# Two adaptively modulated transformer blocks with pooling, several attentions and feed-forward layers

A Trainium2 kernel in Tile, and a series of changes to it. Each change is traced through the code, then its result is given.

The kernel keeps the residual in eight tiles `self.x[k]` and runs most weight matmuls as three TensorE products over high and low F32R parts, with `Slabs` loading weights into `raw` and splitting them into `whi` and `wlo`. The modulation vectors in `mod[0]` and `mod[1]` are built a column at a time: beyond groups 0 and 1 of `mod[0]`, which `qkv` forms, `ada_run` loads a block, forms a dot product with `self.c`, and after eight blocks adds the bias `b_ada0` or `b_ada1` to the whole group. `weave` interleaves Python generators while the kernel is traced: it always advances the one with the smallest share, which is the sum of its yielded costs divided by its weight. Dependencies between tiles follow this traced order, so a read traced before a write sees the older contents. In block 1 three generators are woven: attention in `main`, pooling and its output projection in `fill`, and 24 blocks of `ada_run` that begin after a delay of `ADA0`.

## The inputs

The reference program's inputs, by name, type and shape:

~~~text
x: float32 [1, 512, 1024]
c: float32 [1, 1024]
w_ada: float32 [1, 1024, 6144]
b_ada: float32 [1, 6144]
norm1_g: float32 [1, 1024]
w_in: float32 [1, 1024, 1280]
q_norm_g: float32 [1, 64]
k_norm_g: float32 [1, 64]
w_pool: float32 [1, 4, 128, 128]
pool_scale: float32 [1, 512]
w_out: float32 [1, 1024, 1024]
norm2_g: float32 [1, 1024]
w_up: float32 [1, 1024, 5632]
conv_w: float32 [1, 3, 5632]
conv_b: float32 [1, 5632]
w_down: float32 [1, 2816, 1024]
c_2: float32 [1, 1024]
w_ada_2: float32 [1, 1024, 6144]
b_ada_2: float32 [1, 6144]
g_pre_mix_2: float32 [1, 1024]
w_in_2: float32 [1, 1024, 5704]
w_up_a_2: float32 [1, 512, 1024]
w_up_b_2: float32 [1, 512, 1024]
w_out_2: float32 [1, 1024, 1024]
g_post_mix_2: float32 [1, 1024]
g_pre_ffn_2: float32 [1, 1024]
w_ff1_2: float32 [1, 1024, 4096]
w_ff2_2: float32 [1, 4096, 1024]
g_post_ffn_2: float32 [1, 1024]
~~~

## The kernel

This version passes the check below. Parts that the changes do not touch are left out, as marked.

~~~python
import math
import numpy as np
import concourse.bass as bass
import concourse.tile as tile
from concourse import mybir
F32 = mybir.dt.float32
F32R = mybir.dt.float32r
AF = mybir.ActivationFunctionType
ALU = mybir.AluOpType
AX = mybir.AxisListType
T = 512
D = 1024
KC = 8
NTB = 4
EPS = 1e-6
NEG = -1.0e30
FAR = -3.0e38
GONE = -3.4e38
SET_SIGMOID = 2
SET_LN_EXP = 6
FF1_PIECES = ((0, 8), (8, 6), (14, 4), (18, 4))
FF2_PIECES = ((0, 8), (8, 8), (16, 8), (24, 4), (28, 4))
P1 = set()
POOL_LO = {("up", 1), ("w_up", 0), ("w_up", 1), ("qkb", 0), ("qkb", 1), ("ff1", 0), ("ff1", 1), ("w_down", 3, 1), ("wo2", 3), ("wo2", 2)}
TURN=1
TT=3
ATT_A=30000
LAG_A=2
LAG_1=3
ATT_B=24500
TOPK=45000
HEAD=12000
ADA0=9000
KP=400
ADAP={1,4,7}
ADAT=36000
MT=78800
PTM=4
UP={0}
ALL = slice(0, T)
HALVES = (slice(0, T // 2), slice(T // 2, T))
POOL_WINDOWS = (2, 4, 8, 16)
def weave(*gens):
    live = [[0.0, i, g, float(tot)] for i, (g, tot) in enumerate(gens)]
    while live:
        live.sort(key=lambda e: (e[0], e[1]))
        e = live[0]
        try:
            e[0] += next(e[2]) / e[3]
        except StopIteration:
            live.remove(e)
def slab_cols(n):
    return 256 if n > 4 else 512
def ff_plan(pieces):
    plan, done = [], 0
    end = sum(pieces[-1])
    for p, (j0, n) in enumerate(pieces):
        stop = end if p + 2 >= len(pieces) else j0 + n + 2
        plan += [("up", j) for j in range(done, stop)] + [("down", p)]
        done = stop
    return plan
def take(g, n):
    for _ in range(n):
        for c in g:
            yield c
            break
def late(g, cost):
    yield cost
    yield from g
def drain(g):
    for _ in g:
        pass
class Slabs:
# ... lines 74 to 82 left out
    def add(self, key, src, k, c):
        self.todo.append((key, src, k, c))
    def load_to(self, n):
        K = self.K
        while self.nload < min(n, len(self.todo), self.cap):
            key, src, k, c = self.todo[self.nload]
            raw = K.wraw.tile([128, 2048], F32, name="raw", tag="raw")
            K.nc.sync.dma_start(raw[:, :k * c], src)
            self.raw[self.nload] = raw
            if key[0] == "up":
                self.rawt[self.nload] = raw
            self.nload += 1
    def split_to(self, q):
        K, P = self.K, self.parts
        q = min(q, P * len(self.todo))
        while self.nsplit < q:
# ... lines 99 to 102 left out
            if p == 0:
# ... lines 104 to 109 left out
                else:
                    hi = K.whl.tile([128, 2048], F32R, name="whi", tag="whi")
                    lo = K.whl.tile([128, 2048], F32R, name="wlo", tag="wlo")
# ... lines 113 to 123 left out
    def get(self, key):
        i = self.nget
        assert self.todo[i][0] == key, (self.todo[i][0], key)
        self.split_to(self.parts * (i + 1))
        self.nget += 1
        self.cur = i
        del self.hl[i]
        return self.chunks.pop(i)
    def raw_of(self, key):
        i = self.nget
        assert self.todo[i][0] == key
        self.load_to(i + 1)
        return self.rawt[i]
    def tick(self, frac):
        self.split_to(int(self.parts * (self.cur + self.lead + frac) + 1e-6))
class Kern:
    def __init__(self, tc, io):
        self.tc, self.nc, self.io = tc, tc.nc, io
        self._lo = 0
        self.lo_cycle = ("v",)
    def lo_eng(self, i, key):
        if key in POOL_LO or key in P1:
            return self.nc.gpsimd
        return self.nc.vector if self.lo_cycle[i % len(self.lo_cycle)] == "v" else self.nc.gpsimd
    def act_load(self, idx):
        nc = self.nc
        ins = mybir.InstLoadActFuncSet(name=nc.get_next_instruction_name(), act_func_set_id=idx, ins=[], outs=[])
        nc.scalar.add_instruction(ins)
        return nc.cur_bb.bb.instructions
    def behind(self, ins, first):
        self.tc.add_manual_dep(ins, first.name,
                               mybir.DependencyInfo(mybir.DependencyClass.NoSync, mybir.DependencyReason.DATA),
                               reason="in turn")
    def table(self, idx=None):
# ... lines 158 to 160 left out
        users = [i for i in traced[n0:] if getattr(i, "func", None) in (AF.Exp, AF.Ln, AF.Sigmoid, AF.Abs)]
        if last is not None:
            for i in users:
                self.behind(i, last)
# ... lines 165 to 167 left out
        for i in users:
            self.behind(load, i)
        if not users:
            self.behind(load, [i for i in traced if i.engine == load.engine][-2])
        self.loaded = (len(nc.cur_bb.bb.instructions), load)
    def bank(self, tag, dt=F32):
        t = self.ps.tile([128, 512], dt, name="ps" + tag, tag=tag, bufs={"a": 3, "b": 3, "c": 2}[tag])
        return t
    def mm3(self, ps, lh, ll, rh, rl, start, stop, **kw):
        mm = self.nc.tensor.matmul
        mm(ps, lh, rh, start=start, stop=False, **kw)
        mm(ps, lh, rl, start=False, stop=False, **kw)
        mm(ps, ll, rh, start=False, stop=stop, **kw)
    def setup(self, ctx):
        tc, nc, io = self.tc, self.nc, self.io
        enter = ctx.enter_context
        self.const = enter(tc.tile_pool(name="const", bufs=1))
        self.main = enter(tc.tile_pool(name="main", bufs=1))
        self.wraw = enter(tc.tile_pool(name="wraw", bufs=3))
        self.whl = enter(tc.tile_pool(name="whl", bufs=2))
        self.tmp = enter(tc.tile_pool(name="tmp", bufs=2))
        self.ps = enter(tc.tile_pool(name="ps", bufs=1, space=bass.MemoryType.PSUM))
        main, const = self.main, self.const
        cols = const.tile([128, io["cols"].shape[1]], F32, name="cols")
# ... lines 192 to 197 left out
        self.x = [main.tile([128, T], F32, name=f"x{k}") for k in range(KC)]
        ones = const.tile([128, 128], F32, name="ones")
        nc.gpsimd.memset(ones, 1.0)
        self.ones = ones
        identr = const.tile([128, 128], F32R, name="identr")
# ... lines 203 to 206 left out
        nones = self.tmp.tile([128, 128], F32, name="nones", tag="ht")
        nc.gpsimd.memset(nones, -1.0)
        nonesr = const.tile([128, 128], F32R, name="nonesr")
        nc.gpsimd.tensor_copy(nonesr, nones)
        self.nones = nonesr
        ntri = const.tile([128, 128], F32R, name="ntri")
# ... lines 213 to 215 left out
        cmask = const.tile([128, 128], F32, name="cmask")
# ... lines 217 to 220 left out
        smask = const.tile([128, 384], F32R, name="smask")
        zero = self.tmp.tile([128, 384], F32, name="zero", tag="ht")
# ... lines 223 to 226 left out
        self.eps = const.tile([128, 1], F32, name="eps")
        nc.gpsimd.memset(self.eps, EPS)
        self.HH = main.tile([128, KC, T], F32R, name="HH")
        self.HL = main.tile([128, KC, T], F32R, name="HL")
        self.hh = [self.HH[:, k] for k in range(KC)]
        self.hl = [self.HL[:, k] for k in range(KC)]
        self.mod = [const.tile([128, 48], F32, name=f"mod{b}") for b in range(2)]
    def ada_vec(self, which):
        nc = self.nc
        c = self.adap.tile([128, D], F32, name="c", tag="c", bufs=1)
        sg = self.adap.tile([128, D], F32, name="sg", tag="ada", bufs=3)
        nc.sync.dma_start(c, self.io["c"][which].to_broadcast([128, D]))
        nc.scalar.activation(sg, c, AF.Sigmoid)
        nc.vector.tensor_tensor(c, c, sg, op=ALU.mult)
        self.c = c
    def ada_load(self, which, block):
        a = self.adap.tile([128, D], F32, name="ada", tag="ada", bufs=3)
        self.nc.sync.dma_start(a, self.io["w_ada"][which][block])
        return a
    def ada_dot(self, which, a, col):
        nc = self.nc
        nc.vector.scalar_tensor_tensor(a, a, 1.0, self.c, op0=ALU.mult, op1=ALU.mult,
                                       accum_out=self.mod[which][:, col:col + 1])
    def in_turn(self):
        traced = self.nc.cur_bb.bb.instructions
        ins = traced[-1]
        for i in reversed(traced[self.loaded[0]:-1]):
            if i.engine == ins.engine:
                self.behind(ins, i)
                return
    def ada_run(self, which, groups, after):
        nc = self.nc
        todo = [g * KC + m for g in groups for m in range(KC)]
        q = [self.ada_load(which, b) for b in todo[:2]]
        for i, b in enumerate(todo):
            if i + 2 < len(todo):
                q.append(self.ada_load(which, todo[i + 2]))
            a = q.pop(0)
            if which == 0 and i % 8 in ADAP:
                nc.gpsimd.tensor_tensor(a, a, self.c, op=ALU.mult)
                nc.scalar.activation(a, a, AF.Copy, accum_out=self.mod[which][:, b:b + 1])
            else:
                self.ada_dot(which, a, b)
                self.in_turn()
            if b % KC == KC - 1:
                g = b // KC
                sl = slice(g * KC, (g + 1) * KC)
                md = self.mod[which][:, sl]
                nc.vector.tensor_tensor(md, md, self.col[f"b_ada{which}"][:, sl], op=ALU.add)
                if g in after:
                    after[g]()
            yield 1100
    def gain(self, which, g, gname, name, plus_one=True):
        t = self.const.tile([128, KC], F32, name=name)
        self.nc.vector.scalar_tensor_tensor(t, self.mod[which][:, g * KC:(g + 1) * KC],
                                            1.0 if plus_one else 0.0, self.col[gname],
                                            op0=ALU.add, op1=ALU.mult)
        return t
    def stat_add(self, k, src, ts=ALL):
# ... lines 286 to 290 left out
        sq = self.tmp.tile([128, T], F32, name="sq", tag="sq")[:, :ts.stop - ts.start]
# ... lines 292 to 294 left out
    def stat_tiles(self, pool):
        self.acc = [pool.tile([128, T], F32, name=f"acc{i}") for i in range(2)]
        self.rstd = pool.tile([128, T], F32, name="rstd")
    def stat_sum(self, ts=ALL):
        st = self.bank("c")[:, :ts.stop - ts.start]
        for i in range(2):
            self.nc.tensor.matmul(st, self.ones, self.acc[i][:, ts], start=i == 0, stop=i == 1)
        return st
    def stat_end(self, ts=ALL):
        return self.rstd_of(self.stat_sum(ts), ts=ts)
    def rsqrt(self, r, u, t, between=None, src=None):
# ... lines 306 to 310 left out
        nc.scalar.activation(r, r, AF.Exp, scale=-0.5)
        if between is not None:
            between()
        nc.vector.tensor_tensor(t, r, r, op=ALU.mult)
        nc.vector.scalar_tensor_tensor(t, t, -0.5, u, op0=ALU.mult, op1=ALU.mult)
        nc.vector.scalar_tensor_tensor(r, t, 1.5, r, op0=ALU.add, op1=ALU.mult)
    def rstd_of(self, st, between=None, ts=ALL):
        nc = self.nc
        n = ts.stop - ts.start
        r = self.rstd[:, ts]
        u = self.tmp.tile([128, T], F32, name="var", tag="ht")[:, :n]
        t = self.tmp.tile([128, T], F32, name="nwt", tag="ht")[:, :n]
        nc.vector.tensor_scalar(u, st, 1.0 / D, EPS, op0=ALU.mult, op1=ALU.add)
        self.rsqrt(r, u, t, between, st)
        return r
    def h_chunk(self, k, rstd, gs, sh, between=None, ts=ALL):
        nc = self.nc
        t = self.tmp.tile([128, T], F32, name="ht", tag="ht")[:, :ts.stop - ts.start]
        nc.vector.scalar_tensor_tensor(t, self.x[k][:, ts], gs, rstd, op0=ALU.mult, op1=ALU.mult)
        hi, lo = self.hh[k][:, ts], self.hl[k][:, ts]
        nc.scalar.activation(hi, t, AF.Identity, bias=sh)
        if between is not None:
            between()
        nc.vector.scalar_tensor_tensor(lo, t, sh, hi.bitcast(F32), op0=ALU.add, op1=ALU.subtract)
        return self.hh[k], self.hl[k]
    def block(self, ps, w, c0, act, ks, width=128):
        wh, wl = w
        n = len(ks)
        for i, (kw, ka) in enumerate(ks):
            ah, al = act[ka]
            self.mm3(ps, wh[kw][:, c0:c0 + width], wl[kw][:, c0:c0 + width], ah, al, i == 0, i == n - 1)
            yield 650
    def halves(self, ws, act, ks, use, then):
        def mm(m, ps, ts, i):
            (wh, wl), c0 = ws[m]
            kw, ka = ks[i]
            ah, al = act[ka]
            self.mm3(ps, wh[kw][:, c0:c0 + 128], wl[kw][:, c0:c0 + 128], ah[:, ts], al[:, ts],
                     m % 2 == 0 and i == 0, i == len(ks) - 1, skip_group_check=True)
        for ts in HALVES:
            for m0 in range(0, KC, 4):
# ... lines 352 to 359 left out
                for m in range(4):
                    if not outer:
                        for i in range(len(ks)):
                            mm(m0 + m, ps[m], ts, i)
# ... lines 364 to 368 left out
    def qkv(self, pool):
        nc, io = self.nc, self.io
        gs = self.const.tile([128, KC], F32, name="gs1")
        sh = self.const.tile([128, KC], F32, name="sh1")
        b1 = self.const.tile([128, KC], F32, name="b1")
        self.wp = pool.tile([128, 4, 128], F32, name="wpr")
        self.band = pool.tile([128, 4, 160], F32, name="band")
        self.rq = pool.tile([128, 2, NTB, 64], F32, name="rq")
        self.rk = pool.tile([128, 2, NTB, 2, 64], F32, name="rk")
        gq = pool.tile([128, 2, 2, 64], F32, name="gqk", tag="pe", bufs=4)
        places = ((self.adap, "ada", 3), (pool, "pT", 2), (pool, "qT", 2), (self.adap, "ada", 3),
                  (pool, "pT", 2), (pool, "qT", 2), (self.adap, "ada", 3))
        ada, raw, whl = {}, {}, {}
        def load(i):
            k = i % KC
            po, tag, bufs = places[i % 7]
            ada[i] = po.tile([128, D], F32, name="sada", tag=tag, bufs=bufs)
# ... lines 386 to 399 left out
            if i < KC:
                nc.sync.dma_start(self.x[k], io["x"][k])
                if k % 2 == 0:
                    t = (pool.tile([128, 2048], F32, name="wq", tag=("pu", "kT")[k // 2]) if k < 4 else
                         self.wraw.tile([128, 2048], F32, name="raw", tag="raw"))
                    raw[k], raw[k + 1] = t[:, :768], t[:, 768:1536]
                nc.sync.dma_start(raw[k], io["w_qkv"][k])
        def split(k):
            if k % 2 == 0:
                t = [self.whl.tile([128, 2048], F32R, name="w" + n, tag="w" + n) for n in ("hi", "lo")]
                whl[k], whl[k + 1] = [[u[:, c:c + 768] for u in t] for c in (0, 768)]
            hi, lo = whl[k]
            nc.scalar.copy(hi, raw[k])
            (nc.gpsimd if k else nc.vector).tensor_tensor(lo, raw[k], hi.bitcast(F32), op=ALU.subtract)
# ... lines 414 to 419 left out
        acc = pool.tile([128, T], F32, name="acc", tag="pe", bufs=4)
        self.brow = pool.tile([128, 768], F32, name="brow")
        self.rs1 = self.const.tile([128, NTB], F32, name="rs1")
        def prod(k):
            hi, lo = self.h[k]
            rh, rl = whl[k]
            for tb in range(NTB):
# ... lines 427 to 429 left out
                self.mm3(kv[tb // 2][:, (tb % 2) * 256:(tb % 2) * 256 + 256], hi[:, ts], lo[:, ts],
                         rh[:, 512:], rl[:, 512:], start=k == 0 and tb % 2 == 0, stop=k == KC - 1,
                         skip_group_check=True)
        for k in range(KC):
            load(k + 6)
            kk = slice(k, k + 1)
            self.ada_dot(0, ada.pop(k), KC + k)
            nc.vector.scalar_tensor_tensor(gs[:, kk], self.mod[0][:, KC + k:KC + k + 1], b1[:, kk],
                                           self.col["norm1_g"][:, kk], op0=ALU.add, op1=ALU.mult)
# ... lines 439 to 443 left out
            sq = self.tmp.tile([128, T], F32, name="sq", tag="sq") if k else acc
# ... lines 445 to 451 left out
        for tb in range(NTB):
            nc.tensor.matmul(st[:, tb:tb + 1], acc[:, tb * 128:(tb + 1) * 128], self.ones[:, :1], start=True,
                             stop=True)
        prod(KC - 1)
        rows = self.brow, pool.tile([128, 768], F32, name="brow1", tag="hst", bufs=2)
        def shift(k):
            if k < 2:
                load(k + 14)
            kk = slice(k, k + 1)
            self.ada_dot(0, ada.pop(KC + k), k)
            nc.vector.tensor_tensor(sh[:, kk], self.mod[0][:, kk], self.col["b_ada0"][:, kk], op=ALU.add)
            if k == 0:
# ... lines 464 to 468 left out
            else:
                t = pool.tile([128, 768], F32, name="brow2", tag="hst", bufs=2)
# ... lines 471 to 473 left out
        su = self.tmp.tile([128, 2, NTB], F32, name="su1", tag="ht")
# ... lines 475 to 491 left out
    def add_rows(self):
        nc = self.nc
        ps = [self.bank("c") for _ in range(2)]
        nc.tensor.matmul(ps[1][:, :256], self.ones, self.brow[:, 512:], start=True, stop=True)
        nc.tensor.matmul(ps[0], self.ones, self.brow[:, :512], start=True, stop=True)
        for x, c in ((self.kf, 0), (self.v1, 128)):
            nc.vector.tensor_tensor(x, x, ps[1][:, None, c:c + 128].to_broadcast([128, NTB, 128]), op=ALU.add)
        nc.scalar.copy(self.brow[:, :512], ps[0])
# ... lines 500 to 508 left out
    def head_norm_rope(self, pool, x, cos, sin, eng):
        nc = self.nc
        sq = self.tmp.tile([128, T], F32, name="hsq", tag="sq")
        sv = sq.rearrange("p (a b) -> p a b", b=64)
        nc.scalar.activation(sv, x, AF.Square)
        ss = pool.tile([128, 8], F32, name="hss", tag="hss", bufs=2)
        su = pool.tile([128, 2, 8], F32, name="hsu", tag="hsu", bufs=2)
# ... lines 516 to 527 left out
    def k_prep(self, pool):
# ... lines 529 to 534 left out
        st = [pool.tile([128, 8, 2, 64], F32R, name="hst", tag="hst", bufs=2) for _ in range(2)]
# ... lines 536 to 548 left out
    def q_prep(self, pool, tb):
# ... lines 550 to 557 left out
        st = pool.tile([128, 8, 2, 64], F32R, name="hst", tag="hst", bufs=2)
        nc.scalar.copy(st[:, :, 0], qf)
        nc.vector.tensor_tensor(st[:, :, 1], qf, st[:, :, 0].bitcast(F32), op=ALU.subtract)
        qT = self.qT[tb] = pool.tile([128, 8, 128], F32R, name="qT", tag="qT", bufs=2)
# ... lines 562 to 568 left out
    def u_pool(self, pool):
        nc, io = self.nc, self.io
        wp, band = self.wp, self.band
        u = pool.tile([128, NTB, 512], F32, name="pu", tag="pu")
        ur = pool.tile([128, T], F32, name="ur", tag="pe", bufs=4)
        for s in range(2):
            raw = self.W.raw_of(("up", s))
            wh, wl = self.W.get(("up", s))
            for half in range(2):
                ps = self.bank("a")
                for i in range(2):
                    ts = slice((2 * half + i) * 128, (2 * half + i + 1) * 128)
                    for k in range(KC):
                        hh, hl = self.h[k]
                        self.mm3(ps[:, i * 256:(i + 1) * 256], hh[:, ts], hl[:, ts], wh[k], wl[k],
                                 i == 0 and k == 0, k == KC - 1, skip_group_check=True)
                        if k % 2:
                            yield 650
# ... lines 587 to 598 left out
        ps = self.bank("a")
        nc.tensor.matmul(ps, self.ones, ur, start=True, stop=True)
        nc.scalar.copy(ur, ps)
        for tb in range(NTB):
# ... lines 603 to 606 left out
        for g in range(4):
            lo, hi = POOL_WINDOWS[g] // 2 - 1, POOL_WINDOWS[g] // 2
            ps = self.bank("a")
            for tb in range(NTB):
# ... lines 611 to 617 left out
                for a, b, c in cuts:
                    nc.tensor.matmul(ps[:, a:b], u[:, tb, g * 128:(g + 1) * 128], band[:, g, c:c + b - a],
                                     start=a == 0, stop=tb == 3, skip_group_check=True)
                yield 300
            pm = self.tmp.tile([128, T], F32, name="pm", tag="ht")
            nc.scalar.copy(pm, ps)
            if last is not None:
                self.pool_out(wp, *last)
                yield 850
# ... lines 627 to 629 left out
    def pool_out(self, wp, g, pm):
        nc = self.nc
        ps = self.bank("a")
        nc.tensor.matmul(ps, wp[:, g], pm, start=True, stop=True)
        hi, lo = self.hh[4 + g], self.hl[4 + g]
        scale = self.col["pool_scale"][:, g:g + 1]
        nc.scalar.activation(hi, ps, AF.Copy, scale=scale)
        nc.vector.scalar_tensor_tensor(lo, ps, scale, hi.bitcast(F32), op0=ALU.mult, op1=ALU.subtract)
    def soft_a(self, pool, lhsT, rhs, W, Wn, mask, scale):
# ... lines 639 to 642 left out
        e = pool.tile([128, T], F32, name="pe", tag="pe", bufs=4)
        st = pool.tile([128, 4], F32, name="pst", tag="pst", bufs=6)
        if mask is None:
            nc.vector.tensor_reduce(st[:, 1:2], ps[:, :W], axis=AX.X, op=ALU.max, negate=True)
            if scale != 1.0:
                nc.vector.tensor_scalar(st[:, 1:2], st[:, 1:2], scale, None, op0=ALU.mult)
# ... lines 649 to 657 left out
    def soft_n(self, e, st, W):
        nc = self.nc
        nc.vector.reciprocal(st[:, 3:4], st[:, 2:3])
        nc.gpsimd.tensor_scalar(e[:, :W], e[:, :W], st[:, 3:4], 1.0, op0=ALU.mult, op1=ALU.mult)
    def soft_b(self, e, W, pT, hh):
# ... lines 663 to 668 left out
        self.alt = getattr(self, "alt", 0) + 1
        if self.alt % PTM if self.alt < 33 else self.alt % 2:
            nc.scalar.copy(dst, ps[:, :W])
        else:
            nc.vector.tensor_copy(dst, ps[:, :W])
    def soft_c(self, out, pT, first, nb, vs):
        nc = self.nc
        for j in range(nb):
            for hh in range(2):
                nc.tensor.matmul(out[64 * hh:64 * hh + 64], vs(j, hh), pT[:, hh, j],
                                 start=first and j == 0, stop=j == nb - 1,
                                 tile_position=(0, 64 * hh), skip_group_check=True)
    def soft_units(self, pool, units, arrive, q, k, v, out, causal, mask, scale, done, lag=2):
        st, pTs = {}, {}
        for i in range(len(units) + lag + 1):
            if 0 < i <= len(units):
                self.soft_n(*st[i - 1][0], st[i - 1][1])
            if i < len(units):
                qb, p, hh = units[i]
                yield from arrive(i)
                W = 128 * (qb + 1) if causal else T
# ... lines 690 to 693 left out
            if 0 <= j < len(units):
                qb, p, hh = units[j]
                (e, s), W = st.pop(j)
                if hh == 0:
                    pTs[qb, p] = pool.tile([128, 2, NTB, 128], F32, name="pT", tag="pT", bufs=2)
# ... lines 699 to 708 left out
    def att1(self, pp, sp):
# ... lines 710 to 712 left out
        def arrive(i):
            if i % 8 == 0:
                if i == 0:
                    yield from self.q_prep(pp, 0)
                if i < 24:
                    yield from self.q_prep(pp, i // 8 + 1)
                self.prepped = i // 8
        def out(qb, p):
            if p == 0:
                banks[qb] = self.bank("b")
            return banks[qb][:, p * 128:(p + 1) * 128], p == 0
# ... lines 724 to 732 left out
        yield from self.soft_units(
            sp, units, arrive, lambda qb, p, hh: self.qT[qb][:, 2 * p + hh],
            lambda p, hh: (self.kT[:, p // 2, 0], self.kT[:, p // 2, 1]),
            lambda p, j, hh: self.v1[:, j, 64 * (p // 2):64 * (p // 2) + 64], out, False, None, 1.0, done, LAG_1)
    def w_out1(self, name, act):
        nc = self.nc
        for s in range(2):
            w = self.W.get((name, s))
            for b in range(4):
                m = s * 4 + b
                ps = self.bank("b")
                for c in self.block(ps, w, b * 128, act, [(k, k) for k in range(4)]):
                    yield c
                self.W.tick((b + 1) / 4)
                nc.vector.scalar_tensor_tensor(self.x[m], ps, self.mod[0][:, 2 * KC + m:2 * KC + m + 1],
                                               self.x[m], op0=ALU.mult, op1=ALU.add)
    def w_out1_end(self, act, then):
        nc = self.nc
        w = [self.W.get(("wo_att", s)) for s in range(2)]
        def use(m, ps, ts):
            x = self.x[m][:, ts]
            nc.vector.scalar_tensor_tensor(x, ps, self.mod[0][:, 2 * KC + m:2 * KC + m + 1], x,
                                           op0=ALU.mult, op1=ALU.add)
            self.stat_add(m, x, ts)
        yield from self.halves([(w[m // 4], m % 4 * 128) for m in range(KC)], act, [(k, k) for k in range(4)],
                               use, then)
    def norm_to_h(self, gs, sh, ts=ALL):
        rstd = self.stat_end(ts)
        for k in range(KC):
            self.h[k] = self.h_chunk(k, rstd, gs[:, k:k + 1], sh[:, k:k + 1], ts=ts)
    def first_blocks(self, keys):
        ws = [self.W.get(k) for k in keys]
        ps = [self.bank(t) for t in "aaab"]
        for ts in HALVES:
            for b in range(4):
                wh, wl = ws[b // 2]
                c0 = b % 2 * 128
                for k in range(KC):
                    ah, al = self.h[k]
                    self.mm3(ps[b][:, ts], wh[k][:, c0:c0 + 128], wl[k][:, c0:c0 + 128], ah[:, ts], al[:, ts],
                             ts.start == 0 and k == 0, k == KC - 1, skip_group_check=True)
                if ts.start and b > 1:
                    self.W.tick((b - 1) / 2)
        return ps
    def ff1_up(self, pool, j):
# ... lines 778 to 782 left out
        for b in range(2):
# ... lines 784 to 792 left out
            u = pool.tile([128, T], F32, name=f"u{b}", tag=f"u{b}", bufs=2)
# ... lines 794 to 799 left out
            if b == 0:
                sg = pool.tile([128, T], F32, name="sg", tag="sg", bufs=2)
# ... lines 802 to 806 left out
    def new_act(self, pool, j, t, ts=ALL, dst=None):
        nc = self.nc
        if dst is None:
            dst = (pool.tile([128, T], F32R, name="gh", tag="gh", bufs=11),
                   pool.tile([128, T], F32R, name="gl", tag="gl", bufs=11))
# ... lines 812 to 815 left out
    def down(self, name, p, j0, n, use, then):
        c = slab_cols(n)
        if then is not None:
            w = [self.W.get((name, p, s)) for s in range(D // c)]
            yield from self.halves([(w[m * 128 // c], m * 128 % c) for m in range(KC)], self.act,
# ... lines 821 to 831 left out
    def ff1_down(self, p, j0, n, last):
        nc = self.nc
        def use(m, ps, ts):
            x = self.x[m][:, ts]
            nc.vector.scalar_tensor_tensor(x, ps, self.mod[0][:, 5 * KC + m:5 * KC + m + 1], x,
                                           op0=ALU.mult, op1=ALU.add)
            if last:
                self.stat_add(m, x, ts)
# ... lines 840 to 843 left out
        for j in range(j0, j0 + n):
            del self.act[j]
    def ff_order(self, pieces, up, down):
        for kind, i in ff_plan(pieces):
            if kind == "up":
                yield from up(i)
            else:
                yield from down(i, *pieces[i], i + 1 == len(pieces))
    def block1(self, ctx):
# ... lines 853 to 855 left out
        with ExitStack() as es:
            self.adap = es.enter_context(tc.tile_pool(name="adap", bufs=1))
            with tc.tile_pool(name="b1", bufs=1) as pool:
                self.qf = pool.tile([128, NTB, T], F32, name="qf")
                self.kf = pool.tile([128, NTB, 128], F32, name="kf")
                self.v1 = pool.tile([128, NTB, 128], F32, name="v1")
                self.qT = {}
                with tc.manual_schedule():
                    self.lo_cycle = ("p",)
                    self.W.cap = 0
                    self.qkv(pool)
                    self.W.cap = 10 ** 6
                    self.lo_cycle = ("v",)
                self.loaded = (len(nc.cur_bb.bb.instructions), self.lnexp)
                self.kT = pool.tile([128, 2, 2, T], F32R, name="kT", tag="kT")
                self.sh2 = self.mod[0][:, 3 * KC:4 * KC]
                self.mixed = -1
                mix = {k: (self.hh[k], self.hl[k]) for k in range(KC)}
                def g2():
                    self.gs2 = self.gain(0, 4, "norm2_g", "gs2")
                ada = self.ada_run(0, (2, 4, 3, 5), {4: g2})
                end = self.w_out1_end(mix, lambda ts: self.norm_to_h(self.gs2, self.sh2, ts))
                def main():
                    yield HEAD
                    self.add_rows()
                    yield from self.k_prep(pool)
                    yield from self.att1(pool, pool)
                def fill():
                    yield from self.u_pool(pool)
                    yield from self.w_out1("wo_pool", {k: mix[4 + k] for k in range(4)})
                    self.acc, self.rstd = [self.qf[:, i] for i in range(2)], self.qf[:, 2]
                    yield from take(end, 32)
                    assert self.mixed >= 2 and self.prepped == 3
                weave((main(), MT), (fill(), 29000 + 20800 + 10400), (late(take(ada, 24), ADA0), ADAT))
                drain(end)
            self.up0 = self.first_blocks([("w_up", j) for j in range(2)])
            self.table(SET_SIGMOID)
            self.shA = self.mod[1][:, :KC]
            with tc.tile_pool(name="ff1", bufs=1) as pool:
                self.stat_tiles(pool)
                def ada2():
                    yield from ada
                    self.ada_vec(1)
                    def g1():
                        self.gsA = self.gain(1, 1, "g_pre_mix", "gsA")
                    def g2():
                        self.gpA = self.gain(1, 2, "g_post_mix", "gpA", False)
                    def g4():
                        self.gsB = self.gain(1, 4, "g_pre_ffn", "gsB")
                    def g5():
                        self.gpB = self.gain(1, 5, "g_post_ffn", "gpB", False)
                    yield from self.ada_run(1, range(6), {1: g1, 2: g2, 4: g4, 5: g5})
                weave((self.ff_order(FF1_PIECES, lambda j: self.ff1_up(pool, j), self.ff1_down),
                       528 * 650), (ada2(), 64 * 1100))
    def slot(self, tag, dt=F32):
        return self.po.tile([128, T], dt, name=tag, tag=tag)
    def rope16(self, pool, x, n, cs, sn):
        nc = self.nc
        u = pool.tile([128, 4, 16], F32, name="ru", tag="ru", bufs=1)
        nc.gpsimd.tensor_tensor(u[:, :n, :8], x[:, :, 8:16], sn[:, :, :8], op=ALU.mult)
        nc.gpsimd.tensor_tensor(u[:, :n, 8:], x[:, :, :8], sn[:, :, 8:], op=ALU.mult)
        nc.gpsimd.tensor_tensor(x[:, :, :16], x[:, :, :16], cs, op=ALU.mult)
        nc.gpsimd.tensor_tensor(x[:, :, :16], x[:, :, :16], u[:, :n], op=ALU.add)
    def rope_tb(self, tb, n):
        return [self.rope2[:, f, tb][:, None].to_broadcast([128, n, 16]) for f in range(2)]
    def idx_k(self, pool):
# ... lines 922 to 928 left out
        kw = self.tmp.tile([128, T], F32, name="kw", tag="ht")
# ... lines 930 to 934 left out
        kf = self.tmp.tile([128, NTB, 64], F32, name="kf", tag="ht")
        self.wis = pool.tile([128, NTB, 8], F32, name="wis")
# ... lines 937 to 953 left out
    def idx_q(self, pool, s):
# ... lines 955 to 957 left out
        for tb in (1, 2, 3):
# ... lines 959 to 968 left out
            qf = self.tmp.tile([128, 4, 64], F32, name="qf", tag="ht")
# ... lines 970 to 978 left out
    def idx_scores(self, pool, s, qb, st):
        nc = self.nc
        qT = pool.tile([128, 4, 128], F32R, name="qiT", tag="qiT", bufs=2)
# ... lines 982 to 989 left out
        W = 128 * (qb + 1)
        m = self.mask[qb]
        for i in range(4):
# ... lines 993 to 996 left out
            r = self.tmp.tile([128, T], F32, name="rel", tag="sq")
# ... lines 998 to 1008 left out
    def topk(self, pool):
        nc = self.nc
        for qb in (1, 2, 3):
            while self.scored < qb:
                yield 100
            m = self.mask[qb]
            for r in range(16):
                m8 = pool.tile([128, 8], F32, name="m8", tag="m8", bufs=4)
# ... lines 1017 to 1020 left out
    def proj_v(self, key, dst):
        nc = self.nc
        wh, wl = self.W.get(key)
        for g in range(2):
            ps = self.bank("b")
            for i in range(2):
                tb = 2 * g + i
                ts = slice(tb * 128, (tb + 1) * 128)
                for k in range(KC):
                    hh, hl = self.h[k]
                    self.mm3(ps[:, i * 256:(i + 1) * 256], hh[:, ts], hl[:, ts], wh[k], wl[k],
                             i == 0 and k == 0, k == KC - 1, skip_group_check=True)
                    if k % 2:
                        yield 650
# ... lines 1035 to 1037 left out
    def stacks(self, pool):
        return [pool.tile([128, 2, T], F32R, name=n, tag=n, bufs=2) for n in ("sq", "skA", "skB")]
# ... lines 1040 to 1068 left out
    def att_b(self, pool, p, fill):
        nc = self.nc
        while ("b", p) not in self.st:
            yield next(fill)
        S, kA, kB = self.st[("b", p)]
# ... lines 1074 to 1077 left out
        for hh in range(2):
            z = [self.bank("a") for _ in range(3)]
            for j, bk, c0, n in geo:
                for i, kk in enumerate((kA, kB)):
                    nc.tensor.matmul(z[bk][:, c0:c0 + n], kk[:, hh, j * 128:(j + 1) * 128], S[:, hh, T - n:],
                                     start=i == 0 and j < 3, stop=False, skip_group_check=True)
                nc.tensor.matmul(z[bk][:, c0:c0 + 256], self.identr,
                                 self.smask[:, :256] if j == 3 else self.smask[:, 128:],
                                 start=False, stop=True, skip_group_check=True)
            if hh:
                self.zdone = p
            yield 1200
            a = [pool.tile([128, wid[bk]], F32, name=f"at{hh}{bk}", tag=f"at{hh}{bk}") for bk in range(3)]
            sp = []
            for bk in range(3):
# ... lines 1093 to 1097 left out
                hi = pool.tile([128, wid[bk]], F32R, name=f"sh{bk}", tag=f"sh{bk}")
                lo = pool.tile([128, wid[bk]], F32R, name=f"sl{bk}", tag=f"sl{bk}")
# ... lines 1100 to 1103 left out
            for j, bk, c0, n in geo:
                for j2, b2, c2, n2 in geo[j:]:
                    lt = self.ntri if j2 == j else self.nones
                    nn = min(n, n2)
                    for i in range(2):
                        nc.tensor.matmul(z[bk][:, c0 + n - nn:c0 + n], lt, sp[b2][i][:, c2 + n2 - nn:c2 + n2],
                                         start=False, stop=j2 == 3 and i == 1, skip_group_check=True)
                    yield 300
            for bk in range(3):
# ... lines 1113 to 1115 left out
            at[hh] = a
        while self.nv <= p // 2:
            yield next(fill)
        out = self.bank("c")
        vv = self.vv[p // 2]
        for j, bk, c0, n in geo:
            o = c0 + (128 if j == 3 else 0)
            for hh in range(2):
                h = 2 * (p % 2) + hh
                nc.tensor.matmul(out[64 * hh:64 * hh + 64, 128 * j:], vv[:, j, h * 64:h * 64 + 64],
                                 at[hh][bk][:, o:c0 + n], start=j == 0, stop=j == 3,
                                 tile_position=(0, 64 * hh), skip_group_check=True)
            yield 900
        o = self.o["b"][p] = self.slot(f"ob{p}")
        nc.scalar.copy(o, out)
        self.odone = p
    def proj_a(self, pool, tp, p):
        nc = self.nc
        wh, wl = self.W.get(("qka", p))
        S = self.stacks(pool)
        for g in range(2):
            ps = self.bank("b")
            for i in range(2):
                tb = 2 * g + i
                ts = slice(tb * 128, (tb + 1) * 128)
                for k in range(KC):
                    hh, hl = self.h[k]
                    self.mm3(ps[:, i * 256:(i + 1) * 256], hh[:, ts], hl[:, ts], wh[k], wl[k],
                             i == 0 and k == 0, k == KC - 1, skip_group_check=True)
                    if k % 2:
                        yield 650
# ... lines 1147 to 1149 left out
            xf = self.tmp.tile([128, 2, 4, 64], F32, name="xf", tag="ht")
            if tp is None:
                st = [self.slot(f"oa{i}", F32R) for i in range(3)]
            else:
                st = [tp.tile([128, 512], F32R, name=f"xst{i}", tag=f"xst{i}", bufs=2) for i in range(3)]
# ... lines 1155 to 1166 left out
    def turn_a(self):
        nc = self.nc
        while self.turns:
            S, st, g = self.turns.pop(0)
            for kind in range(3):
# ... lines 1172 to 1180 left out
    def att_a(self, pool, fill):
# ... lines 1182 to 1184 left out
        def arrive(i):
            self.unit = i
            while ("a", i // 8) not in self.st:
                yield next(fill)
            if i % 8 == TURN:
                yield from self.turn_a()
        def out(qb, p):
            if qb == 0:
                o[p] = self.bank("b")
            return o[p][:, qb * 128:(qb + 1) * 128], qb == 0
        def done(qb, p):
            if qb == 3:
                dst = self.o["a"][p] = self.slot(f"oa{p}")
                nc.scalar.copy(dst, o[p])
        st = self.st
        yield from self.soft_units(
            pool, units, arrive, lambda qb, p, hh: st["a", p][0][:, hh, qb * 128:(qb + 1) * 128],
            lambda p, hh: (st["a", p][1][:, hh], st["a", p][2][:, hh]),
            lambda p, j, hh: self.vv[2 + p // 2][:, j, (2 * (p % 2) + hh) * 64:(2 * (p % 2) + hh) * 64 + 64],
            out, True, lambda qb: self.mask[qb], 0.125, done, LAG_A)
    def gates(self, pool, m):
        nc = self.nc
        w = self.W.get(("gate", m))
        self.gt[m] = []
        for b in range(2):
# ... lines 1210 to 1217 left out
            else:
                g = pool.tile([128, T], F32, name=f"gt{b}", tag=f"gt{b}", bufs=2)
                nc.scalar.activation(g, ps, AF.Sigmoid)
            self.gt[m].append(g)
    def merge(self, pool):
        nc = self.nc
        self.mg = {}
        for m in range(KC):
# ... lines 1226 to 1233 left out
            for i in range(2):
# ... lines 1235 to 1246 left out
                else:
                    p = pool if mm < 6 else self.po
                    hi = p.tile([128, T], F32R, name=f"mgh{mm}", tag=f"mgh{mm}" if mm < 6 else "g00")
                    lo = p.tile([128, T], F32R, name=f"mgl{mm}", tag=f"mgl{mm}" if mm < 6 else "g01")
# ... lines 1251 to 1253 left out
    def post_norm(self, y, gp, then, ts):
        nc = self.nc
        rstd = self.stat_end(ts)
        for m in range(KC):
            x, t = self.x[m][:, ts], y[m][:, ts]
            nc.vector.scalar_tensor_tensor(t, t, gp[:, m:m + 1], rstd, op0=ALU.mult, op1=ALU.mult)
            (nc.gpsimd if m % 2 else nc.vector).tensor_tensor(x, x, t, op=ALU.add)
            then(m)
    def block2(self, out):
# ... lines 1263 to 1266 left out
        with tc.tile_pool(name="b2o", bufs=1) as po:
            self.po = po
            self.o = {"a": {}, "b": {}}
            with tc.tile_pool(name="b2", bufs=1) as pool:
                rope2 = pool.tile([128, 2, NTB, 16], F32, name="rope2")
# ... lines 1272 to 1274 left out
                for qb in (1, 2, 3):
                    self.mask[qb] = pool.tile([128, 128 * (qb + 1)], F32, name=f"mask{qb}")
                self.vv = {}
                def vtile(i):
                    self.vv[i] = pool.tile([128, NTB, 256], F32, name="vv", tag="vv", bufs=3)
                    return self.vv[i]
# ... lines 1281 to 1284 left out
                with tc.tile_pool(name="b2b", bufs=1) as pb:
# ... lines 1286 to 1304 left out
                    def main():
                        for p in range(4):
                            yield from self.att_b(pb, p, fill)
                    weave((main(), 4 * ATT_B), (fill, 97000), (self.topk(pool), TOPK))
                    drain(self.turn_a())
                with tc.tile_pool(name="b2a", bufs=1) as pa:
                    def filla():
                        for p in range(1, 4):
                            while self.unit < 8 * (p - 1):
                                yield 50
                            yield from self.proj_a(pool, pa, p)
                        yield from self.gates(pa, 0)
# ... lines 1317 to 1319 left out
            with tc.tile_pool(name="b2m", bufs=1) as pm:
                self.gpool = pm
                for n in "ba":
                    self.os[n] = {}
                    for p in range(4):
                        hi = pm.tile([128, T], F32R, name=f"oh{n}{p}")
                        lo = pm.tile([128, T], F32R, name=f"ol{n}{p}")
# ... lines 1327 to 1330 left out
                for s in range(2):
                    self.W.where[("wo2", s + 2)] = lambda s=s: [
                        [pm.tile([128, 512], F32R, name=f"{n}{'ab'[s]}{p}") for p in range(4)] for n in ("oh", "ol")]
# ... lines 1334 to 1336 left out
                *self.acc, self.rstd = (pm.tile([128, T], F32, name="gs", tag=f"gt{i % 2}", bufs=2) for i in range(3))
                w = [self.W.get(("wo2", s)) for s in range(4)]
                def use(m, ps, ts):
                    nc.scalar.copy(y[m][:, ts], ps)
                    self.stat_add(m, y[m][:, ts], ts)
                def then(ts):
                    self.post_norm(y, self.gpA, lambda m: self.stat_add(m, self.x[m][:, ts], ts), ts)
                    self.norm_to_h(self.gsB, self.mod[1][:, 3 * KC:4 * KC], ts)
# ... lines 1345 to 1349 left out
        with tc.tile_pool(name="ff2", bufs=1) as pool:
            self.stat_tiles(pool)
            y = [pool.tile([128, T], F32, name=f"z{m}") for m in range(KC)]
            def use_up(j, ps, ts, dst):
                n = ts.stop - ts.start
                r = pool.tile([128, T], F32, name="r", tag="r", bufs=2)[:, :n]
                t = pool.tile([128, T], F32, name="r2", tag="r2", bufs=2)[:, :n]
                nc.scalar.activation(r, ps, AF.Relu)
                nc.gpsimd.tensor_tensor(t, r, r, op=ALU.mult)
                self.new_act(pool, j, t, ts, dst)
            def up(j):
                if j < 4:
                    return
# ... lines 1363 to 1371 left out
                def use(m, ps, ts):
                    if p == 0:
                        nc.scalar.copy(y[m][:, ts], ps)
                    else:
                        nc.vector.tensor_tensor(y[m][:, ts], ps, y[m][:, ts], op=ALU.add)
                    if last:
                        self.stat_add(m, y[m][:, ts], ts)
                def then(ts):
                    self.post_norm(y, self.gpB, lambda m: nc.sync.dma_start(out[m][:, ts], self.x[m][:, ts]), ts)
# ... lines 1381 to 1386 left out
COLS = (("b_ada0", 48), ("b_ada1", 48), ("norm1_g", 8), ("norm2_g", 8), ("pool_scale", 4),
        ("conv_w", 132), ("conv_b", 44), ("g_pre_mix", 8), ("g_post_mix", 8), ("g_pre_ffn", 8),
        ("g_post_ffn", 8))
def body(tc, io, out, stage=9):
    from contextlib import ExitStack
    nc = tc.nc
    K = Kern(tc, io)
    with ExitStack() as ctx:
        K.setup(ctx)
        W = K.W = Slabs(K, depth=3, lead=1, parts=4)
# ... lines 1397 to 1447 left out
def layout(inp):
    f = {k: np.asarray(v) for k, v in inp.items()}
    C = np.ascontiguousarray
    a = {}
    def slabs(w, c):
        kk, n = w.shape
        return C(w.reshape(kk // 128, 128, n // c, c).transpose(2, 1, 0, 3)).reshape(n // c, 128, -1)
    def kouter(w, per):
        kk, n = w.shape
        return C(w.reshape(kk // 128 // per, per, 128, n).transpose(0, 2, 1, 3)).reshape(kk // 128 // per, 128, -1)
    def col(v):
        return C(v.reshape(-1, 128).T)
# ... lines 1460 to 1509 left out
    def cut(n, i, c):
        return w[:, o[n] + i * c:o[n] + (i + 1) * c]
# ... lines 1512 to 1531 left out
def to_io(a, aps):
    io = dict(zip(a, aps))
    io["w_ada"] = [io["w_ada0"], io["w_ada1"]]
    io["c"] = [io["c0"], io["c1"]]
    io["w_down"] = [io[f"w_down{p}"] for p in range(len(FF1_PIECES))]
    io["w_ff2"] = [io[f"w_ff2{p}"] for p in range(len(FF2_PIECES))]
    return io
def kernel(**inputs):
# ... lines 1540 to 1544 left out
    for name, v in a.items():
        arrays[f"in_{name}"] = v
        args.append(nc.dram_tensor(f"in_{name}", v.shape, mybir.dt.from_np(v.dtype), kind="ExternalInput").ap())
    out = nc.dram_tensor("out_0", (KC, 128, T), F32, kind="ExternalOutput").ap()
# ... lines 1549 to 1554 left out
~~~

## The check

Each version is built for the chip and then run in the instruction-level simulator with its race detector on. The run must end, and the outputs must be finite and agree with the reference within bounds. A version can fail by a data race (a PSUM bank conflict among them), a semaphore race, a deadlock, NaN or inf, wrong values, a read of memory that it has not written, or a refusal by the build. The simulator fills memory that was never written with NaN and refuses most reads of bytes that still belong to an earlier tile. Tile gives a tile its slot at its first write; tiles of one tag take their slots in the order in which the code first writes them, while other ready work may be reordered; a deadlock over slots is found when the kernel is built.

## Change 1, to the kernel above

~~~diff
--- before.py
+++ after.py
@@ -20,22 +20,22 @@
 SET_LN_EXP = 6
 FF1_PIECES = ((0, 8), (8, 6), (14, 4), (18, 4))
 FF2_PIECES = ((0, 8), (8, 8), (16, 8), (24, 4), (28, 4))
-P1 = set()
+P1={('up',0),('wo_pool',0)}
 POOL_LO = {("up", 1), ("w_up", 0), ("w_up", 1), ("qkb", 0), ("qkb", 1), ("ff1", 0), ("ff1", 1), ("w_down", 3, 1), ("wo2", 3), ("wo2", 2)}
 TURN=1
 TT=3
 ATT_A=30000
 LAG_A=2
-LAG_1=3
+LAG_1=2
 ATT_B=24500
 TOPK=45000
 HEAD=12000
-ADA0=9000
+ADA0=15000
 KP=400
-ADAP={1,4,7}
-ADAT=36000
-MT=78800
-PTM=4
+ADAP=set()
+ADAT=40000
+MT=76000
+PTM=100
 UP={0}
 ALL = slice(0, T)
 HALVES = (slice(0, T // 2), slice(T // 2, T))
~~~

The change sends the low-part splits of `("up", 0)` and `("wo_pool", 0)` to GpSimd, empties `ADAP`, and retunes `LAG_1`, `PTM` and the `weave` costs. Two things are to be checked: whether `wlo` for those two slabs is complete before the matmuls of `u_pool` and `w_out1` read it, and whether `ada_run` traces group 2's `b_ada0` add before `w_out1` reads those columns of `mod[0]`.

`lo_eng` returns `nc.gpsimd` for a key in `P1`, so for these two slabs only the engine of the low-part write changes. `wraw` and `whl` are SBUF pools, and `get` calls `self.split_to(self.parts * (i + 1))` before it hands a slab out. The four parts are traced ahead of the matmuls, which wait for the GpSimd writes as for any tile. This place holds.

`weave` advances the generator with the smallest share. `late` yields `ADA0` before any block, and each block yields 1100. The eighth block carries group 2's `b_ada0` add and is traced at share (15000 + 7 × 1100) / 40000 = 0.568. `fill` books 29000 of its 60200 for `u_pool`. The first block of `w_out1` adds 4 × 650, so the first read of `mod[0]` is traced at 31600 / 60200 = 0.525.

No line holds `w_out1` back. At `m = 0` it reads column 16, which has had its dot product since share 0.375 but lacks its bias. The add is ordered after that read, and `self.x[0]` is updated with a wrong gate.

Verdict: it gives wrong values.

Result: the version gave wrong values.

~~~text
output 0 (1, 512, 1024): relative error 4.517e-01 (under 2e-2 is asked for); farthest at (0, 215, 647): -33.51945495605469 for 30.560028076171875
~~~

## Change 2, to the kernel above

~~~diff
--- before.py
+++ after.py
@@ -30,12 +30,12 @@
 ATT_B=24500
 TOPK=45000
 HEAD=12000
-ADA0=9000
+ADA0=15000
 KP=400
-ADAP={1,4,7}
-ADAT=36000
-MT=78800
-PTM=4
+ADAP=set()
+ADAT=35000
+MT=76000
+PTM=100
 UP={0}
 ALL = slice(0, T)
 HALVES = (slice(0, T // 2), slice(T // 2, T))
~~~

The change empties `ADAP`, so that every block of `ada_run` goes through `ada_dot` on VectorE, and retunes `ADA0`, `ADAT`, `MT` and `PTM`. Two things are to be checked: whether each column of `mod[0]` that `w_out1` reads already holds its dot product and its `b_ada0` term in traced order, and whether the `in_turn` edges form no cycle with the slot waits of tag `ada`.

`w_out1` reads column `2 * KC + m` of `mod[0]` after the four yields of 650 of block `m`. `fill` books 29000 of 60200 for `u_pool`, so the reads for `m` = 0, 1 and 2 are traced at shares 31600, 34200 and 36800 over 60200, which are 0.525, 0.568 and 0.611. The dot products of columns 16 to 18 are traced at 15000, 16100 and 17200 over 35000, all below 0.50, so these columns are written. The `b_ada0` add comes only with the eighth block of the group, at (15000 + 7 × 1100) / 35000 = 0.649. Nothing in `w_out1` waits for it. Three gates are read without their bias, the add is ordered behind those reads, and `self.x[0]` to `self.x[2]` take wrong updates.

`in_turn` ties a dot to a VectorE instruction traced before it. Tag `ada` has three slots: the load of block `i + 2` takes the slot of block `i - 1`, whose dot is already traced. Every edge points backward, so no cycle forms and the kernel runs on with wrong numbers.

Verdict: it gives wrong values.

Result: the version gave wrong values.

~~~text
output 0 (1, 512, 1024): relative error 5.019e-01 (under 2e-2 is asked for); farthest at (0, 238, 575): -60.66016387939453 for -0.24200868606567383
~~~

## Change 3, to the kernel above

~~~diff
--- before.py
+++ after.py
@@ -26,16 +26,16 @@
 TT=3
 ATT_A=30000
 LAG_A=2
-LAG_1=3
+LAG_1=2
 ATT_B=24500
 TOPK=45000
 HEAD=12000
-ADA0=9000
+ADA0=15000
 KP=400
-ADAP={1,4,7}
-ADAT=36000
-MT=78800
-PTM=4
+ADAP=set()
+ADAT=40000
+MT=76000
+PTM=100
 UP={0}
 ALL = slice(0, T)
 HALVES = (slice(0, T // 2), slice(T // 2, T))
@@ -744,6 +744,8 @@
                 for c in self.block(ps, w, b * 128, act, [(k, k) for k in range(4)]):
                     yield c
                 self.W.tick((b + 1) / 4)
+                while not self.ready:
+                    yield 50
                 nc.vector.scalar_tensor_tensor(self.x[m], ps, self.mod[0][:, 2 * KC + m:2 * KC + m + 1],
                                                self.x[m], op0=ALU.mult, op1=ALU.add)
     def w_out1_end(self, act, then):
@@ -873,7 +875,10 @@
                 mix = {k: (self.hh[k], self.hl[k]) for k in range(KC)}
                 def g2():
                     self.gs2 = self.gain(0, 4, "norm2_g", "gs2")
-                ada = self.ada_run(0, (2, 4, 3, 5), {4: g2})
+                def g1():
+                    self.ready = True
+                self.ready = False
+                ada = self.ada_run(0, (2, 4, 3, 5), {2: g1, 4: g2})
                 end = self.w_out1_end(mix, lambda ts: self.norm_to_h(self.gs2, self.sh2, ts))
                 def main():
                     yield HEAD
~~~

The change retunes `LAG_1`, `PTM`, `ADAP` and the `weave` costs, and makes `w_out1` yield until `ada_run` has called a group 2 callback that sets `self.ready`. Two things are to be checked: whether `self.ready` becomes true only after group 2 of `mod[0]` has its `b_ada0` term, and whether the PSUM `b` bank held across that wait leaves `att1` the banks it needs.

In `ada_run` the call `after[g]()` stands behind the `tensor_tensor` that adds `b_ada0` to `md`, in the same step. With `{2: g1, 4: g2}`, `g1` runs once, when all eight dots of group 2 and their add are traced. `self.ready = False` is set before the generators start. `w_out1` comes to its first read at share (29000 + 4 × 650) / 60200 = 0.525, while the add is due at (15000 + 7 × 1100) / 40000 = 0.568. It yields 50 at a time until `ada_run` has the smaller share, so all eight reads find final columns.

During the wait `w_out1` holds one `b` bank of three and asks for no other. `att1` opens one `b` bank per `qb`, at `p == 0`, and the wait covers 0.043 of the share in which `main` passes four `qb` of eight units. The work that ends the wait needs no PSUM: `ada_load`, `ada_dot` and the add touch `ada` tiles, `self.c`, `self.col` and `mod[0]`. The held bank is read and released without a further bank.

Verdict: it passes the check.

Result: the version passed the check.

## Change 4, on top of change 3

~~~diff
--- before.py
+++ after.py
@@ -26,7 +26,7 @@
 TT=3
 ATT_A=30000
 LAG_A=2
-LAG_1=2
+LAG_1=3
 ATT_B=24500
 TOPK=45000
 HEAD=12000
@@ -744,8 +744,6 @@
                 for c in self.block(ps, w, b * 128, act, [(k, k) for k in range(4)]):
                     yield c
                 self.W.tick((b + 1) / 4)
-                while not self.ready:
-                    yield 50
                 nc.vector.scalar_tensor_tensor(self.x[m], ps, self.mod[0][:, 2 * KC + m:2 * KC + m + 1],
                                                self.x[m], op0=ALU.mult, op1=ALU.add)
     def w_out1_end(self, act, then):
@@ -875,10 +873,7 @@
                 mix = {k: (self.hh[k], self.hl[k]) for k in range(KC)}
                 def g2():
                     self.gs2 = self.gain(0, 4, "norm2_g", "gs2")
-                def g1():
-                    self.ready = True
-                self.ready = False
-                ada = self.ada_run(0, (2, 4, 3, 5), {2: g1, 4: g2})
+                ada = self.ada_run(0, (2, 4, 3, 5), {4: g2})
                 end = self.w_out1_end(mix, lambda ts: self.norm_to_h(self.gs2, self.sh2, ts))
                 def main():
                     yield HEAD
~~~

The change sets `LAG_1` back to 3 and removes the `self.ready` flag, its callback and the wait in `w_out1`, keeping the other retuned constants. Two things are to be checked: whether the `weave` costs alone place group 2's `b_ada0` add before the reads of `mod[0]` in `w_out1`, and whether `mixed` and `prepped` reach the values that `fill` asserts after `take(end, 32)`.

With the flag gone, only shares order `ada_run` against `w_out1`. `late` yields 15000 first and each block 1100, over `ADAT` = 40000. The eighth block, where `b % KC == KC - 1` lets the `b_ada0` add be traced, runs at share 22700 / 40000 = 0.568. `fill` has weight 60200, of which 29000 is booked for `u_pool`. Four yields of 650 later, at 31600 / 60200 = 0.525, `w_out1` traces its update for `m = 0`.

That update is the smaller share and goes first. Column 16 of `mod[0]` was written by its dot at 15000 / 40000 = 0.375, so the read finds a finite value without the bias. The add is then a write after that read and cannot correct it. `self.x[0]` carries a wrong gate into everything that follows.

The lines that raise `mixed` are not printed; `prepped` becomes 3 in `arrive(24)` of 32 units, and `fill` asserts only when its 60200 is spent and `main` has been brought to a like share. The assertion writes no tile, so it leaves the wrong update standing.

Verdict: it gives wrong values.

Result: the version gave wrong values.

~~~text
output 0 (1, 512, 1024): relative error 4.795e-01 (under 2e-2 is asked for); farthest at (0, 238, 575): -59.160987854003906 for -0.24200868606567383
~~~
